# A change to a kernel

A Trainium2 kernel in raw Bass. Each change is traced through the code before it is run; then its result is given, and at the end why.

## The inputs

From the reference program:

~~~python
D_MODEL = 2048
BATCH = 1
SEQ = 256
DEPTH = 1
DEC_BATCH = 8
DEC_SEQ = 1
PAST_LEN = 2048
PAGE_SIZE = 128
D_MIX = D_MODEL
D_HGRN = D_MIX // 2
HGRN_DK = 128
HGRN_DV = 128
HGRN_HEADS = D_HGRN // HGRN_DV
D_FORGET = HGRN_HEADS * HGRN_DK
D_POOL = D_MIX - D_HGRN
POOL_WINDOWS = (2, 4, 8, 16)
N_POOL = len(POOL_WINDOWS)
D_PG = D_POOL // N_POOL
POOL_BUF = max(POOL_WINDOWS) - 1
D_IN = 2 * D_FORGET + 2 * D_HGRN + D_POOL
D_FF = -(-(8 * D_MODEL) // (3 * 256)) * 256
PLE_DIM = 256
CHUNK = 16
EPS = 1e-6
kernel_name = "hymba_hgrn2_multiscale_pool_decoder"
_drawn_inputs = setup_inputs
def setup_inputs(seed: int = 0) -> dict:
    key = jax.random.key(seed)
    ks = jax.random.split(key, 20)
    f32 = jnp.float32
    def nrm(k, shape, scale):
        return jax.random.normal(k, shape, f32) * scale
    def gain(k, shape):
        return 1.0 + 0.02 * jax.random.normal(k, shape, f32)
    return {
        'x_prompt': nrm(ks[0], (BATCH, SEQ, D_MODEL), 1.0),
        'x_sample': nrm(ks[1], (DEC_BATCH, DEC_SEQ, D_MODEL), 1.0),
        'state_hgrn': nrm(ks[2], (DEPTH, DEC_BATCH, HGRN_HEADS, HGRN_DK, HGRN_DV), 0.5),
        'state_pool': nrm(ks[3], (DEPTH, DEC_BATCH, POOL_BUF, D_POOL), 1.0),
        'p_prompt': nrm(ks[4], (DEPTH, BATCH, SEQ, PLE_DIM), 1.0),
        'p_sample': nrm(ks[5], (DEPTH, DEC_BATCH, DEC_SEQ, PLE_DIM), 1.0),
        'g_mix': gain(ks[6], (DEPTH, D_MODEL)),
        'w_in': nrm(ks[7], (DEPTH, D_MODEL, D_IN), D_MODEL ** -0.5),
        'lb_logits': nrm(ks[8], (DEPTH, D_FORGET), 0.5),
        'g_head': gain(ks[9], (DEPTH, HGRN_DV)),
        'w_pool': nrm(ks[10], (DEPTH, N_POOL, D_PG, D_PG), D_PG ** -0.5),
        'pool_scale': gain(ks[11], (DEPTH, D_POOL)),
        'w_out': nrm(ks[12], (DEPTH, D_MIX, D_MODEL), D_MIX ** -0.5),
        'g_ffn': gain(ks[13], (DEPTH, D_MODEL)),
        'w_gate_up': nrm(ks[14], (DEPTH, D_MODEL, 2 * D_FF), D_MODEL ** -0.5),
        'w_down': nrm(ks[15], (DEPTH, D_FF, D_MODEL), D_FF ** -0.5),
        'w_ple': nrm(ks[16], (DEPTH, PLE_DIM, D_MODEL), PLE_DIM ** -0.5),
        'g_ple': gain(ks[17], (DEPTH, D_MODEL)),
        'w_ple_gate': nrm(ks[18], (DEPTH, D_MODEL, D_MODEL), D_MODEL ** -0.5),
        'g_final': gain(ks[19], (D_MODEL,)),
    }
def setup_inputs(seed=0):
    import zlib
    import numpy as np
    out = dict(_drawn_inputs(seed))
    spreads = {}
    factors = {'g_head': 7.106, 'pool_scale': 5.444, 'g_ffn': 4.746, 'g_ple': 7.438, 'g_final': 2.91}
    for name, (base, spread) in spreads.items():
        noise = np.random.default_rng([zlib.crc32(name.encode()), seed]).standard_normal(out[name].shape)
        drawn = base * np.exp(spread * noise) if base else spread * noise
        out[name] = __import__('jax').numpy.asarray(drawn.astype(out[name].dtype))
    for name, factor in factors.items():
        out[name] = (out[name] * factor).astype(out[name].dtype)
    return out
~~~

## The kernel

This version passes the check below. Parts that the changes do not touch are left out, as marked.

~~~python
from contextlib import ExitStack
import numpy as np
import concourse.bass as bass
from concourse import mybir
ALU = mybir.AluOpType
ACT = mybir.ActivationFunctionType
F32 = mybir.dt.float32
F16 = mybir.dt.float16
U8 = mybir.dt.uint8
P = 128
D = 2048
KT = D // P
SEQ = 256
NSAMP = 8
TOK = SEQ + NSAMP
HEADS = 8
# ... lines 17 to 26 left out
COLS = 512
BLOCK_KT = 2
TPG = COLS // P
RAW_SLOTS = 4
HL_SLOTS = 8
AHEAD = 4
# ... lines 33 to 50 left out
    def __init__(self, prev, groups, bpg, closed=False, vstep=None, after_pad=0, dmas=1,
                 narrow=False, by_block=False, tpg=TPG):
        self.dmas, self.narrow = dmas, narrow
        self.groups, self.bpg, self.closed, self.after_pad = groups, bpg, closed, after_pad
# ... lines 55 to 97 left out
for _ in range(OUT_GROUPS - 1):
# ... lines 99 to 101 left out
for _ in range(OUT_GROUPS):
# ... lines 103 to 106 left out
S_DOWN = Stage(S_FFN, D // 256, FT // 4, vstep=FT // 4 + 1, by_block=True, tpg=2)
S_GATE = Stage(S_DOWN, 4, 8, after_pad=1, narrow=True)
# ... lines 109 to 112 left out
IN_KIND = ("q", "f", "v", "q", "f", "v", "g", "g", "u", "u")
IN_HALF = (0, 0, 0, 1, 1, 1, 0, 1, 0, 1)
IN_GATED = (0, 1, 3, 4, 6, 7)
IN_BLOCKS = S_IN.b_end
# ... lines 117 to 123 left out
X_TURN_AT, X_LOAD_AT, PT_AT, CONST_AT = 42, 16, 16, 8
# ... lines 125 to 146 left out
JOBS = [("xs", "dve"), ("xq", "dve"), ("vec", "dve")]
JOBS += [(f"n1_{k}", "dve") for k in range(KT)]
for _b in range(MIX_END):
    if _b == PT_AT:
        JOBS += [(f"pt_{k}", "dve") for k in range(2)]
    for _c in range(QUADS):
# ... lines 153 to 163 left out
        elif _r in (20, 21):
            JOBS += [(f"o_{2 * _c + _r - 20}", "act")]
        elif _r == 22:
            JOBS += [(f"sf_{_c}", "act")]
    for _p in range(PAIRS):
        _r = _b - SAMPLE_AT[_p]
        if _r == 0:
            JOBS += [(f"kv_{_p}", "act")]
        elif _r in (2, 4):
            JOBS += [(f"ou_{_p}_{_r - 2 + j}", "dve") for j in range(2)]
        elif _r == 10:
            JOBS += [(f"os_{_p}", "dve")]
    if _b == BUF_AT:
        JOBS += [("sb", "dve")]
    if _b in U_LAST_AT:
        JOBS += [(f"ut_{U_LAST_AT.index(_b)}", "act")]
    if _b == OSS_AT:
        JOBS += [("oss", "dve")]
    if _b in O_MIX_AT:
# ... lines 183 to 191 stand in the diff
LATE_COLS, LAST_COLS = slice(P, TOK), slice(0, P)
SUMS_BEHIND, LAST_TURNS_BEHIND, JOBS_BEHIND = 30, 8, 6
JOB = {name: n for n, (name, _) in enumerate(JOBS)}
JOB_BANKS = 4
MASKS = P + 2 * (P - 2)
def job_value(name):
    return JOB[name] + 1
def drained_value(n):
    return sum(e == JOBS[n][1] for _, e in JOBS[:n + 1])
def drain_of(name):
    return JOBS[JOB[name]][1], drained_value(JOB[name])
def build(nc, io):
    with ExitStack() as ctx:
        def sb(name, shape, dt=F32):
            return ctx.enter_context(nc.sbuf_tensor(name, shape, dt))
        def sem(name):
            return ctx.enter_context(nc.semaphore(name))
        raw = sb("raw", [P, RAW_SLOTS, BLOCK_KT * COLS])
        hl = sb("hl", [P, 2, HL_SLOTS * BLOCK_KT * COLS], F16)
# ... lines 211 to 214 left out
        big = sb("big", [P, 6 * HEADS * TOK])
        hid = sb("hid", [P, KT * TOK])
        n_hi = nrm[:, 0:KT * TOK // 2].bitcast(F16).rearrange("p (k t) -> p k t", t=TOK)
        n_lo = nrm[:, KT * TOK // 2:].bitcast(F16).rearrange("p (k t) -> p k t", t=TOK)
# ... lines 219 to 223 left out
        h_all = hid[:, :].rearrange("p (k t) -> p k t", t=TOK)
# ... lines 225 to 229 left out
        def part(n):
            return big[:, n * HEADS * TOK:(n + 1) * HEADS * TOK].rearrange("p (h t) -> p h t", t=TOK)
# ... lines 232 to 234 left out
        ff_hi = big[:, 0:FFW].bitcast(F16).rearrange("p (k t) -> p k t", t=TOK)
        ff_lo = big[:, FFW:2 * FFW].bitcast(F16).rearrange("p (k t) -> p k t", t=TOK)
        xn_tok = big[:, 0:2 * D].rearrange("p (a d) -> p a d", a=2)
        ple_tok = big[:, 3 * D:3 * D + 2 * PLE].rearrange("p (a d) -> p a d", a=2)
        ple_smp = big[0:NSAMP, 3 * D + 2 * PLE:3 * D + 3 * PLE]
        vec_rows = big[0:NVEC, 3 * D + 3 * PLE:3 * D + 3 * PLE + P]
        junk = big[:, 4 * D:5 * D]
        masks_f = big[:, 5 * D:5 * D + MASKS]
        spare = xe[:, KT * TOK:]
        comb = spare[:, 0:2 * TOK]
        comb2 = comb.rearrange("p (a t) -> p a t", a=2)
        u2 = spare[:, 2 * TOK:2 * TOK + HALF_T]
# ... lines 247 to 252 stand in the diff
        scores = mix[:, 0:1024].rearrange("p (a h t) -> p a h t", a=2, h=4)
        k_end16 = mix[:, 1536:2560].bitcast(F16).rearrange("p (n h a d) -> p n h a d", n=2, h=4, a=2)
        v16 = mix[:, 2560:3584].bitcast(F16).rearrange("p (n h a v) -> p n h a v", n=2, h=4, a=2)
        sc16 = xe[:, 4160:5696].bitcast(F16).rearrange("p (n a h t) -> p n a h t", n=2, a=3, h=4)
        kv_smp = xe[:, 0:512].bitcast(F16).rearrange("p (s h j d) -> p s h j d", s=2, h=2, j=2)
# ... lines 258 to 280 left out
        ident = sb("ident", [P, P])
# ... lines 282 to 328 left out
        landed = [sem(f"landed{s}") for s in range(RAW_SLOTS)]
        hi_done, lo_done, used = sem("hi_done"), sem("lo_done"), sem("used")
        acc_done, acc_free = sem("acc_done"), sem("acc_free")
        gate_ready = sem("gate_ready")
        job_done = sem("job_done")
        drained = {"act": sem("drained_act"), "dve": sem("drained_dve")}
        x_in = [sem("x_in0"), sem("x_in1"), sem("x_in_smp")]
        id_in, c_in, v_in, p_in, buf_in = sem("id_in"), sem("c_in"), sem("v_in"), sem("p_in"), sem("buf_in")
        state_in = [sem("state_in0"), sem("state_in1")]
        state_out = [sem("state_out0"), sem("state_out1")]
        stored, buf_stored = sem("stored"), sem("buf_stored")
        const_ready, idle_ready, xq_ready, ns_ready = sem("const_ready"), sem("idle_ready"), sem("xq_ready"), sem("ns_ready")
        xs_ready, ns_hi = sem("xs_ready"), sem("ns_hi")
        x_blk_in, masks_ready, x_ready = sem("x_blk_in"), sem("masks_ready"), sem("x_ready")
        sq_ready, mean_ready, rstd_ready, xn_ready = sem("sq_ready"), sem("mean_ready"), sem("rstd_ready"), sem("xn_ready")
        n_hi_ready, n_ready, n_odd = sem("n_hi_ready"), sem("n_ready"), sem("n_odd")
        q16_ready, s_hi_ready, s_lo_ready = sem("q16_ready"), sem("s_hi_ready"), sem("s_lo_ready")
        lev_ready, tot_ready, zero_ready = sem("lev_ready"), sem("tot_ready"), sem("zero_ready")
        tok_hi, sc_ready = sem("tok_hi"), sem("sc_ready")
        sf_out = sem("sf_out")
        pool_ready, pd_hi_ready, pd_ready = sem("pool_ready"), sem("pd_hi_ready"), sem("pd_ready")
        mix_tmp, mix_hi, mix_ready = sem("mix_tmp"), sem("mix_hi"), sem("mix_ready")
        chain = sem("chain")
        esum_ready, hsq_ready, diag_ready = sem("esum_ready"), sem("hsq_ready"), sem("diag_ready")
# ... lines 353 to 358 stand in the diff
        t_ready, sum_ready, p1_ready, up_chain, ff_hi_ready = (
            sem(n) for n in ("t_ready", "sum_ready", "p1_ready", "up_chain", "ff_hi_ready"))
        down_sums, down_p1, h_ready, nh_ready = (sem(n) for n in ("down_sums", "down_p1", "h_ready", "nh_ready"))
        half_done = sem("half_done")
        named = {"used": used, "acc_done": acc_done}
        def ntmp(k):
            return (a32, tg32)[k % 4 // 2][:, k % 2, :]
        def y_bank(eng, name):
            eng.wait_ge(job_done, job_value(name))
            return wrk[:, JOB[name] % JOB_BANKS, :]
        def y_cols(c):
            return slice(Y_GROUPS[c][0] * P, (Y_GROUPS[c][-1] + 1) * P)
        def late_bank(n, cols):
            return n if cols is LATE_COLS else n - LATE_TILES[0]
        def wait_tile(eng, st, i, n, j=0):
            name, value = st.tile_done(i, n, j)
            eng.wait_ge(named[name], value)
        def rows(ap):
            return ap.rearrange("o (k p) n -> p (o k) n", p=P)
        w_in, w_out, w_ple, w_down, w_gate = (rows(io[n]) for n in ("w_in", "w_out", "w_ple", "w_down", "w_ple_gate"))
        w_gu = io["w_gate_up"].rearrange("o (k p) (s n) -> p (o k) s n", p=P, s=2)
        w_pool = io["w_pool"].rearrange("o g (k p) n -> p (o g) k n", p=P)
        block = ctx.enter_context(nc.Block())
        @block.sync
        def _(sp):
            def load(st, i, j, src, first=False):
                if not first:
                    sp.wait_ge(lo_done, st.block(i, j) - st.raw_before(i, j) + 1)
                s = st.raw_slot(j)
                dst = raw[:, s, :]
                if st.dmas == 2:
                    dst = dst.rearrange("p (k s n) -> p k s n", k=BLOCK_KT, s=2)
                    for half in range(2):
                        sp.dma_start(dst[:, :, half, :], src[:, :, half, :]).then_inc(landed[s], 16)
                    return
                if len(src.shape) == 3:
                    dst = dst.rearrange("p (k n) -> p k n", k=src.shape[1])
                elif len(src.shape) == 4:
                    dst = dst.rearrange("p (g k n) -> p g k n", g=src.shape[1], k=src.shape[2])
                sp.dma_start(dst, src).then_inc(landed[s], 16)
            def std(w):
                return lambda i, j: w[:, 2 * j:2 * j + 2, bass.ds(i * COLS, COLS)]
# ... lines 401 to 404 left out
            sp.dma_start(x_tok[:, 0, :], io["x_prompt"][0, 0:P, :]).then_inc(x_in[0], 16)
            sp.dma_start(x_tok[:, 1, :], io["x_prompt"][0, P:SEQ, :]).then_inc(x_in[1], 16)
# ... lines 407 to 415 left out
            for i, st in enumerate(S_OUT_P):
                for j in range(4):
                    load(st, 0, j, std(w_out)(i, 4 + j))
            for j in range(4):
                load(S_PLE, 0, j, w_ple[:, :, j * COLS:(j + 1) * COLS])
            for j in range(8):
                load(S_FFN0, 0, j, w_gu[:, 2 * j:2 * j + 2, :, 0:256])
            with sp.Fori(0, S_FFN.groups) as i:
                for j in range(8):
                    load(S_FFN, i, j, gate_up(i, j))
            with sp.Fori(0, S_DOWN.groups) as i:
                for j in range(S_DOWN.bpg):
                    load(S_DOWN, i, j, w_down[:, 4 * j:4 * j + 4, bass.ds(i * 256, 256)])
            for j in range(8):
                load(S_GATE, 0, j, std(w_gate)(0, j))
            with sp.Fori(1, S_GATE.groups - 1) as i:
                for j in range(8):
                    load(S_GATE, i, j, std(w_gate)(i, j))
            for j in range(8):
                load(S_GATE, S_GATE.groups - 1, j, one_tile(w_gate)(S_GATE.groups - 1, j))
            sp.wait_ge(y_scaled, 1)
            sp.dma_start(io["y_prompt"][0, P:SEQ, 0:Y_EARLY], y_tok[:, 1, 0:Y_EARLY]).then_inc(stored, 16)
            sp.wait_ge(y_scaled, 2)
            sp.wait_ge(drained["act"], drain_of("yp_3_1")[1])
            sp.dma_start(io["y_prompt"][0, P:SEQ, Y_EARLY:], y_tok[:, 1, Y_EARLY:]).then_inc(stored, 16)
            sp.wait_ge(drained["act"], drain_of("yq")[1])
            sp.dma_start(io["y_sample"].rearrange("b o (k d) -> (b o k) d", d=P), y_smp).then_inc(stored, 16)
            for n, cols in enumerate((slice(0, Y_CUT), slice(Y_CUT, Y_LATE))):
                sp.wait_ge(y_scaled, 3 + n)
                sp.dma_start(io["y_prompt"][0, 0:P, cols], y_tok[:, 0, cols]).then_inc(stored, 16)
            sp.wait_ge(stored, 16 * 6)
            sp.wait_ge(buf_stored, 16 * 3)
            sp.wait_ge(sf_out, 16 * QUADS)
            sp.wait_ge(state_out[0], 16 * PAIRS)
            sp.wait_ge(state_out[1], 16 * PAIRS)
        @block.gpsimd
        def _(pool):
# ... lines 453 to 455 left out
            for name, n in VEC_ROWS:
                at = VEC_AT[name][0]
                src = io[name].rearrange("a (k p) -> (a k) p", p=P) if name != "g_final" else \
                    io[name].rearrange("(k p) -> k p", p=P)
                pool.dma_start(vec_rows[at:at + n, :], src).then_inc(v_in, 16)
# ... lines 461 to 465 left out
            pool.wait_ge(drained["dve"], drain_of(f"n1_{KT - 1}")[1])
# ... lines 467 to 472 left out
            def x_blocks(ns):
                for n in ns:
                    m, q = n // 4, n % 4
                    pool.wait_ge(lo_done, X_LOAD_AT + AHEAD + 2 * n // 3)
                    src = io["x_prompt"][0, 32 * m:32 * m + 32, :].rearrange("r (k q f) -> r k q f", q=4, f=32)
                    pool.dma_start(x_blk[32 * q:32 * q + 32, :, 32 * m:32 * m + 32], src[:, :, q, :]).then_inc(x_blk_in, 16)
# ... lines 479 to 484 left out
            for p in range(PAIRS):
                for h in (2 * p, 2 * p + 1):
                    pool.wait_ge(drained["dve"], drain_of(f"ou_{p}_3")[1])
# ... lines 488 to 496 left out
                if p == 1:
                    pool.wait_ge(job_done, job_value("sb"))
                    nc.gpsimd.memset(kv_wide[1], 0.0).then_inc(zero_ready, 1)
                    pool.dma_start(io["new_pool_sample"][0, :, 0:POOL_BUF - 1, :], io["state_pool"][0, :, 1:POOL_BUF, :])\
                        .then_inc(buf_stored, 16)
            pool.wait_ge(drained["act"], drain_of("ut_1")[1])
            pool.dma_start(io["new_pool_prompt"][0, 0, :, :], u_last[0:POOL_BUF, :]).then_inc(buf_stored, 16)
            pool.dma_start(io["new_pool_sample"][0, :, POOL_BUF - 1, :], u_last[POOL_BUF:, :]).then_inc(buf_stored, 16)
            for k in range(1, KT, 2):
# ... lines 506 to 511 stand in the diff
                act.wait_ge(landed[st.raw_slot(j)], 16 * st.landed(i, j))
                b = st.block(i, j)
                if not (isinstance(b, int) and b < HL_SLOTS):
                    act.wait_ge(used, b - st.hl_before(i, j) + 1)
                nc.scalar.activation(hi[:, st.hl_slot(j, half), :], raw[:, st.raw_slot(j), :], ACT.Copy,
# ... lines 517 to 529 left out
            def group(st, i, evac, nxt=None, between=None, done=AHEAD, late=0):
                for j in range(done, st.bpg):
                    split(st, i, j)
                    if between and j == AHEAD + 1:
                        between()
                if nxt is None:
                    for j in range(AHEAD - late):
                        split(st, i + 1, j)
                else:
                    for j in range(min(AHEAD, nxt.bpg)):
                        split(nxt, 0, j)
                evac()
                for j in range(AHEAD - late, AHEAD):
                    split(st, i + 1, j)
            def wait_job(name):
                act.wait_ge(job_done, job_value(name))
            act.dma_start(ident[:], io["c_ident"]).then_inc(id_in, 16)
# ... lines 547 to 559 left out
            def x_scaled(c):
                cols = slice(c * COLS, (c + 1) * COLS)
                nc.scalar.activation(xn_tok[:, 1, cols], x_tok[:, 1, cols], ACT.Copy, scale=rs10[:, 1:2]).then_inc(xn_act, 1)
            x_scaled(0)
            act.wait_ge(xs_ready, 1)
            nc.scalar.activation(n_hi[:, :, SEQ:TOK], xs_n, ACT.Copy).then_inc(ns_hi, 1)
# ... lines 566 to 579 left out
            def evict_in(i):
# ... lines 581 to 585 left out
                dst = v_all if IN_KIND[i] == "v" else u_all
                for n in range(TPG):
                    wait_tile(act, S_IN, i, n)
                    if IN_KIND[i] == "v":
# ... lines 590 to 592 left out
                        nc.scalar.activation(smp, acc[:, n, SEQ:TOK], ACT.Copy, scale=C_N).then_inc(acc_free, 1)
# ... lines 594 to 596 left out
            def pack_keys(c, l):
                if l == 0:
                    act.wait_ge(acc_free, TPG * (3 * c + 2))
                    if c:
                        wait_job(f"lv_{c - 1}_{LEVELS - 2}")
                        act.wait_ge(drained["act"], drain_of(f"o_{2 * c - 1}")[1])
                else:
                    act.wait_ge(lev_ready, 16 * c + 2 * l + 1)
                    wait_job(f"lv_{c}_{l - 1}")
                k = k_all[:, 4 * c:4 * c + 4, 0:SEQ].rearrange("p h (a n s k) -> p a h n s k", a=2, s=2, k=1 << l)
                to = k_pack.rearrange("p h (n s k) -> p h n s k", s=2, k=1 << l)
# ... lines 608 to 610 left out
            def quad_part(c, r):
                if r in range(0, 14, 2):
                    pack_keys(c, r // 2)
                if r in (9, 11):
                    name = f"vt_{2 * c + (r - 9) // 2}"
                    wait_job(name)
                    nc.scalar.activation(v16[:, 0, r - 9:r - 7], wrk[:, JOB[name] % JOB_BANKS, :]
                                         .rearrange("p (h a v) -> p h a v", h=2, a=2), ACT.Copy, scale=TSCALE).then_inc(tok_hi, 1)
                elif r == 16:
                    wait_job(f"cr_{c}")
                    nc.scalar.activation(sc16[:, 0, 2], wrk[:, JOB[f"cr_{c}"] % JOB_BANKS, :]
                                         .rearrange("p (h t) -> p h t", h=4), ACT.Copy, scale=TSCALE).then_inc(tok_hi, 1)
                elif r == 17:
                    act.wait_ge(drained["dve"], drain_of(f"lv_{c}_{LEVELS - 2}")[1])
                    nc.scalar.activation(sc16[:, 0, 0:2], scores, ACT.Copy, scale=TSCALE).then_inc(tok_hi, 1)
                elif r in (18, 19):
                    name = f"ks_{2 * c + r - 18}"
                    wait_job(name)
                    nc.scalar.activation(k_end16[:, 0, 2 * r - 36:2 * r - 34], wrk[:, JOB[name] % JOB_BANKS, :]
                                         .rearrange("p (h a v) -> p h a v", h=2, a=2), ACT.Copy, scale=TSCALE).then_inc(tok_hi, 1)
                elif r in (20, 21):
                    p = 2 * c + r - 20
                    wait_job(f"o_{p}")
                    if p:
                        act.wait_ge(drained["act"], drain_of(f"o_{p - 1}")[1])
# ... lines 636 to 650 left out
            def sample_part(p, r):
# ... lines 652 to 658 left out
                elif r in (5, 6):
                    h = 2 * p + r - 5
                    act.wait_ge(drained["dve"], drain_of(f"ou_{p}_3")[1])
                    if p:
                        wait_job(f"os_{p - 1}")
                    nc.scalar.activation(s_hi[h % 2], state[:, h % 2], ACT.Copy).then_inc(s_hi_ready, 1)
# ... lines 665 to 674 left out
            def square_h(i):
                for n in range(TPG):
                    act.wait_ge(acc_free, S_OUT_P[i].tile(0, n) + 1)
                    act.wait_ge(out_chain, i * TPG + (n + 1))
                    nc.scalar.activation(gate_t[:, n, :], h_all[:, i * TPG + n, :], ACT.Square).then_inc(hsq_ready, 1)
            for b in range(MIX_END):
# ... lines 681 to 693 left out
                if b in U_LAST_AT:
                    n = U_LAST_AT.index(b)
                    wait_job(f"ut_{n}")
                    nc.scalar.activation(u_last[:, n * 512:(n + 1) * 512],
                                         wrk[0:POOL_BUF + NSAMP, JOB[f"ut_{n}"] % JOB_BANKS, :], ACT.Copy)\
                        .then_inc(drained["act"], 1)
                if b == PD_HI_AT:
                    act.wait_ge(pool_ready, len(WINDOWS))
                    act.wait_ge(pd_ready, 1)
                    nc.scalar.activation(pd_hi, pd_all, ACT.Copy, scale=NSCALE).then_inc(pd_hi_ready, 1)
# ... lines 704 to 714 left out
            for j in range(4):
# ... lines 716 to 724 left out
                for k in ((), range(0, 2), range(2, 6), range(6, KT))[j]:
# ... lines 726 to 728 left out
                    nc.scalar.activation(n_hi[:, k, :], ntmp(k), ACT.Copy).then_inc(n_hi_ready, 1)
# ... lines 730 to 735 left out
            def ff_high(i):
                act.wait_ge(ffn_chain, i + 1)
                nc.scalar.activation(ff_hi[:, bass.ds(i * 2, 2), :], a32[:], ACT.Copy).then_inc(ff_hi_ready, 1)
            def ffn_group(i, nxt, i_nxt):
# ... lines 740 to 749 left out
                nc.scalar.activation(comb[:, 0:HALF_T], banks[1].p1, ACT.Copy).then_inc(p1_ready, 1)
# ... lines 751 to 753 left out
            def next_high(i):
                act.wait_ge(h_ready, i + 1)
                at = bass.ds(i * 2, 2)
                nc.scalar.activation(n_hi[:, at, :], h_all[:, at, :], ACT.Copy, scale=HSCALE).then_inc(nh_ready, 1)
            def down_group(i, half, nxt, first=False):
# ... lines 759 to 772 left out
                if not first:
                    act.wait_ge(used, S_DOWN.block(i, S_DOWN.bpg - 1) + (1 if nxt is S_DOWN else 0))
                    nc.scalar.activation(comb[:, 0:HALF_T], banks[half].p1, ACT.Copy).then_inc(down_p1, 1)
            down_group(0, 0, S_DOWN, first=True)
            down_group(1, 1, S_DOWN)
            with act.Fori(1, S_DOWN.groups // 2 - 1) as i:
                down_group(i * 2, 0, S_DOWN)
                down_group(i * 2 + 1, 1, S_DOWN)
            down_group(S_DOWN.groups - 2, 0, S_DOWN)
            down_group(S_DOWN.groups - 1, 1, S_GATE)
            act.wait_ge(e_ready, KT)
            group(S_GATE, 0, lambda: gates(S_GATE, 0, range(TPG), C_H), between=lambda: next_high(S_DOWN.groups - 1))
# ... lines 785 to 806 stand in the diff
            nc.scalar.activation(rs[:, 1:3], rs[:, 1:3], ACT.Sqrt).then_inc(rstd_ready, 1)
            late_sigmoid(2, LAST_COLS, 3)
            act.wait_ge(rs_final, 1)
            nc.scalar.activation(y_tok[:, 1, Y_LATE:], y_bank(act, "yp_3_1"), ACT.Copy, scale=rs[:, 1:2])\
                .then_inc(drained["act"], 1)
            nc.scalar.activation(y_smp, y_bank(act, "yq")[:, 0:P], ACT.Copy, scale=rs[:, 2:3]).then_inc(drained["act"], 1)
# ... lines 813 to 816 left out
            nc.scalar.activation(y_tok[:, 0, Y_LATE:], y_bank(act, "yp_3_0"), ACT.Copy, scale=rs[:, 0:1])\
                .then_inc(drained["act"], 1)
            act.wait_ge(drained["act"], drain_of("yp_3_0")[1])
            act.dma_start(io["y_prompt"][0, 0:P, Y_LATE:], y_tok[:, 0, Y_LATE:]).then_inc(stored, 16)
        @block.vector
        def _(dve):
            links = [0]
            stt, ts, tt = nc.vector.scalar_tensor_tensor, nc.vector.tensor_scalar, nc.vector.tensor_tensor
            def link(ins):
                if isinstance(ins, str):
                    dve.wait_ge(drained["dve"], drain_of(ins)[1])
# ... lines 828 to 835 left out
            def group(st, i, evac, nxt=None, between=None, done=AHEAD, late=0):
                later = [(st, i, j) for j in range(done, st.bpg)]
                later += [(st, i + 1, j) for j in range(AHEAD - late)] if nxt is None else \
                    [(nxt, 0, j) for j in range(min(AHEAD, nxt.bpg))]
                for n, s in enumerate(later):
                    split(*s)
                    if between:
                        between(n)
                evac()
                for j in range(AHEAD - late, AHEAD):
                    split(st, i + 1, j)
            def wait_job(name):
                dve.wait_ge(job_done, job_value(name))
# ... lines 849 to 852 left out
            def token_rstd(name, n):
                ts(ss[:, 0:2], bank(name)[:, 0:2], 1.0 / D, EPS, ALU.mult, ALU.add)
                link(drain(ts(ss[0:NSAMP, 2:3], bank(name)[0:NSAMP, 2:3], 1.0 / D, EPS, ALU.mult, ALU.add), name))
# ... lines 856 to 858 left out
            def rstd_row(name, n):
                link(drain(ts(h_sq, bank(name)[:, 0:TOK], 1.0 / D, EPS, ALU.mult, ALU.add), name))
# ... lines 861 to 863 left out
            def drain(ins, name):
                ins.then_inc(drained["dve"], 1)
                return name
# ... lines 867 to 880 left out
            link(drain(nc.vector.tensor_copy(x_s, bank("xs")[:, 0:KT * NSAMP].rearrange("p (k b) -> p k b", b=NSAMP)), "xs"))
# ... lines 882 to 885 left out
            drain(ts(ss10[:, 2:], bank("xq")[:, 0:NSAMP], 1.0 / D, EPS, ALU.mult, ALU.add), "xq")
# ... lines 887 to 889 left out
            dve.wait_ge(drained["dve"], drain_of("xq")[1])
            nc.vector.reciprocal(rs10, ss10).then_inc(mean_ready, 1)
            wait_job("vec")
            drain(nc.vector.tensor_copy(vec[:], bank("vec")[:, 0:NVEC]), "vec")
            dve.wait_ge(drained["dve"], drain_of("vec")[1])
# ... lines 895 to 915 left out
            tt(n_lo[:, :, SEQ:TOK], xs_n, n_hi[:, :, SEQ:TOK], ALU.subtract).then_inc(ns_ready, 1)
            for k in range(KT):
# ... lines 918 to 924 left out
                drain(stt(n_lo[:, k, 0:SEQ], bank(f"n1_{k}")[:, 0:SEQ], gm8[:, k:k + 1], n_hi[:, k, 0:SEQ],
# ... lines 926 to 1006 left out
            def sample_halves(c):
# ... lines 1008 to 1013 left out
                src = [x[:, hs, SEQ:TOK].unsqueeze(3).to_broadcast([P, 4, NSAMP, 2]) for x in (k_all, v_all)]
# ... lines 1015 to 1025 left out
            def take_scores(c, l):
                name = f"lv_{c}_{l}"
                dve.wait_ge(drained["dve"], drain_of(f"lv_{c}_{l - 1}" if l else f"dg_{c}_1")[1])
                src = bank(name).rearrange("p (h a k) -> p a h k", h=4, a=2)
# ... lines 1030 to 1088 left out
            def window(g):
# ... lines 1090 to 1093 left out
                dst = win[0]
# ... lines 1095 to 1097 left out
                while m < w:
                    last, dst = dst, win[n % 2]
# ... lines 1100 to 1148 left out
            for b in range(MIX_END):
# ... lines 1150 to 1224 left out
                if b in range(X_TURN_AT, X_TURN_AT + KT // 2):
                    ks = slice(2 * (b - X_TURN_AT), 2 * (b - X_TURN_AT) + 2)
# ... lines 1227 to 1292 left out
            def token_sums(t, x, f):
                r11, r21, r12, r22 = quarters(x)
                t1, t3, t2, t4 = (t[:, :, k] for k in range(4))
                dst, x, y, op = ((t1, r12, r11, ALU.subtract), (t3, r12, r22, ALU.add), (t2, t1, r22, ALU.add),
# ... lines 1297 to 1392 left out
            def next_low(i):
                dve.wait_ge(nh_ready, i + 1)
                at = bass.ds(i * 2, 2)
                stt(n_lo[:, at, :], h_all[:, at, :], HSCALE, n_hi[:, at, :], ALU.mult, ALU.subtract).then_inc(n_ready, 2)
# ... lines 1397 to 1489 left out
            def gate_tile(i, n, summed=True):
                dve.wait_ge(gate_ready, i * TPG + (SIG_GATE + n + 1))
                h = tile_of(h_all, i, n)
                stt(tg32[:, 0, :], gate_t[:, n, :], one(g_ple, i, n), tile_of(e_all, i, n),
                    ALU.mult, ALU.mult).then_inc(acc_free, 1)
                dve.wait_ge(acc_free, S_GATE.tile(i, n) + 1)
# ... lines 1496 to 1501 left out
            def evac_gate(i):
                for n in range(TPG):
                    gate_tile(i, n)
            at, n = VEC_AT["g_ple"]
            g_ple = vec[:, at:at + n]
            gf = VEC_AT["g_final"][0]
            g_fin = vec[:, gf:gf + KT]
            def gained(i, ns=range(TPG)):
                for n in ns:
# ... lines 1511 to 1524 stand in the diff
                stt(t, gate_t[:, n, cols], one(g_ple, last_gate, n), tile_of(e_all, last_gate, n)[:, cols],
                    ALU.mult, ALU.mult).then_inc(tail_chain, 1)
                dve.wait_ge(tail_chain, at + 1)
                tt(h, h, t, ALU.add).then_inc(tail_chain, 1)
# ... lines 1529 to 1533 left out
            def late_gain(n, toks):
                h = tile_of(h_all, last_gate, n)[:, toks]
                ts(h, h, one(g_fin, last_gate, n), None, ALU.mult).then_inc(hg_part, 1)
            def late_rstd(name, at, n, cols, value):
                v, r = ss[:, cols], rs[:, cols]
                wait_job(name)
                link(drain(ts(v, bank(name)[:, 0:n], 1.0 / D, EPS, ALU.mult, ALU.add), name))
                nc.vector.reciprocal(r, v).then_inc(mean_ready, 1)
                dve.wait_ge(rstd_ready, at)
                newton(r, v, rt[:, 0:n]).then_inc(rs_final, 1)
                dve.wait_ge(rs_final, value)
            def scaled(a, cols):
                ts(y_tok[:, a, cols], y_tok[:, a, cols], rs[:, a:a + 1], None, ALU.mult).then_inc(y_scaled, 1)
# ... lines 1547 to 1561 stand in the diff
            dve.wait_ge(tail_chain, 7)
            both = [x[:, SEQ:TOK].unsqueeze(2).to_broadcast([P, NSAMP, KT]) for x in (h_ssq, h_sq)]
            tt(smp_sums.rearrange("p (b k) -> p b k", k=KT), both[0], both[1], ALU.add).then_inc(tail_chain, 1)
            late_gain(2, slice(P, SEQ))
            dve.wait_ge(tail_chain, 6)
            late_gain(3, slice(P, SEQ))
# ... lines 1568 to 1574 stand in the diff
            late_gain(2, LAST_COLS)
# ... lines 1576 to 1582 stand in the diff
        def _(pe):
            mm = nc.tensor.matmul
            def first_block(small):
                for kk in range(BLOCK_KT):
                    pe.wait_ge(drained["dve"], drain_of(f"n1_{kk}")[1])
                    for n in range(TPG):
                        out, cols = acc[:, n, 0:TOK], slice(kk * COLS + n * P, kk * COLS + (n + 1) * P)
                        mm(out, hi[:, 0, cols], n_hi[:, kk, :], start=kk == 0, stop=False)
                        mm(out, hi[:, 0, cols], n_lo[:, kk, :], start=False, stop=False)
                        last = mm(out, lo[:, 0, cols], n_hi[:, kk, :], start=False, stop=False)
# ... lines 1593 to 1595 left out
                for _ in small:
                    pass
            def stream(st, i, x_hi, x_lo, ready=None, layout=None, sigmoid_frees=False, woven=None, blocks=None):
                for j in range(blocks or st.bpg):
                    pe.wait_ge(lo_done, st.block(i, j) + 1)
                    if ready:
                        ready(j)
                    small = woven(j) if woven else iter(())
                    narrow = st.one_tile(i)
                    if st is S_IN and j == 0 and i == 0:
                        first_block(small)
                        continue
                    for n in (j // 2,) if narrow else range(TPG):
                        if j == 0 or st.closed or (narrow and j % 2 == 0):
                            t = st.tile(i, n, j)
                            if st is S_IN and IN_KIND[i - 1] == "f":
                                pe.wait_ge(gate_ready, TPG * IN_GATED.index(i - 1) + n + 1)
                            elif sigmoid_frees:
                                pe.wait_ge(gate_ready, t - (S_GATE.t0 - SIG_GATE) - (TPG - 1))
                            elif not (isinstance(t, int) and t < TPG):
                                pe.wait_ge(acc_free, t - (TPG - 1))
                        out = acc[:, n, 0:TOK]
                        for kk in range(8 if narrow else BLOCK_KT):
                            at, kt = layout(j, n, kk) if layout else (kk * COLS + n * P, BLOCK_KT * j + kk)
                            if narrow:
                                at, kt = kk * P, 8 * (j % 2) + kk
                            wh = hi[:, st.hl_slot(j), at:at + P]
                            wl = lo[:, st.hl_slot(j), at:at + P]
                            first = kk == 0 and (j == 0 or st.closed)
                            final = kk == BLOCK_KT - 1 and (j == st.bpg - 1 or st.closed)
                            if narrow:
                                first, final = kk == 0 and j % 2 == 0, kk == 7 and j % 2 == 1
                            mm(out, wh, x_hi[:, kt, :], start=first, stop=False)
                            next(small, None)
                            mm(out, wh, x_lo[:, kt, :], start=False, stop=False)
                            next(small, None)
                            last = mm(out, wl, x_hi[:, kt, :], start=False, stop=final)
                            if narrow:
                                if kk == 7:
                                    last.then_inc(used, 1)
                            elif kk == BLOCK_KT - 1:
                                if n == TPG - 1:
                                    last.then_inc(used, 1)
                                elif final:
                                    last.then_inc(acc_done, 1)
                            next(small, None)
                    for _ in small:
                        pass
# ... lines 1644 to 1647 left out
            def job(name):
                n = JOB[name]
                if n >= JOB_BANKS:
                    pe.wait_ge(drained[JOBS[n - JOB_BANKS][1]], drained_value(n - JOB_BANKS))
                return wrk[:, n % JOB_BANKS, :]
# ... lines 1653 to 1663 left out
            last.then_inc(job_done, 1)
# ... lines 1665 to 1667 left out
            mm(job("xq")[:, 0:NSAMP], ones[:], xs_ssq, start=True, stop=True).then_inc(job_done, 1)
            idle_matmuls(IDLE_MMS[2])
            pe.wait_ge(v_in, 16 * len(VEC_ROWS))
            nc.tensor.transpose(job("vec")[:, 0:NVEC], vec_rows, ident[0:NVEC, 0:NVEC]).then_inc(job_done, 1)
# ... lines 1672 to 1676 left out
            def n_features(k):
# ... lines 1678 to 1683 left out
                nc.tensor.transpose(out[:, P:SEQ], xn_tok[:, 1, k * P:(k + 1) * P], ident[:]).then_inc(job_done, 1)
# ... lines 1685 to 1688 left out
            def first_ready(j):
                if j == 0:
                    pe.wait_ge(ns_ready, 1)
                else:
                    pe.wait_ge(drained["dve"], drain_of(f"n1_{2 * j + 1}")[1])
# ... lines 1694 to 1698 left out
            def ple_features():
# ... lines 1700 to 1705 left out
                for k, out in enumerate(outs):
                    nc.tensor.transpose(out[:, SEQ:TOK], ple_smp[:, k * P:(k + 1) * P], ident[0:NSAMP, 0:NSAMP])\
                        .then_inc(job_done, 1)
# ... lines 1709 to 1780 left out
            def pair_out(p):
# ... lines 1782 to 1784 left out
                for h in range(2):
                    hq = 2 * (p % 2) + h
                    for q, parts in enumerate(((0,), (2, 1))):
                        dst = out[:, (2 * h + q) * P:(2 * h + q + 1) * P]
# ... lines 1789 to 1888 left out
            def out_ready(j):
                if j == 0:
                    pe.wait_ge(drained["dve"], drain_of("ot_1")[1])
                    pe.wait_ge(mix_ready, 2)
                if j == 2:
                    pe.wait_ge(drained["dve"], drain_of(f"ot_{PAIRS - 1}")[1])
            for i, st in enumerate(S_OUT_O):
# ... lines 1896 to 1899 left out
                stream(st, 0, m_hi, m_lo, ready=out_ready if i == 0 else None,
                       woven=lambda j: behind(JOBS_BEHIND, in_jobs(IN_BLOCKS + 4 * i + j)))
# ... lines 1902 to 1904 left out
            def token_sums(name, summed, value):
# ... lines 1906 to 1910 left out
                last.then_inc(job_done, 1)
            def sum_h(j):
                if j == 1:
                    token_sums("hs", out_chain, TPG + KT)
                if j == 2:
# ... lines 1916 to 1918 left out
                    mm(out[:, SEQ:TOK], ones[0:NSAMP, :], diag_smp, start=True, stop=True).then_inc(job_done, 1)
# ... lines 1920 to 1975 left out
            mm(out[:, 0:TOK], ones[:], e_ssq, start=True, stop=True).then_inc(job_done, 1)
# ... lines 1977 to 2011 left out
            down_group(0, 0, plain=True)
            down_group(1, 1)
            with pe.Fori(1, S_DOWN.groups // 2 - 1) as i:
                down_group(i * 2, 0)
# ... lines 2016 to 2037 stand in the diff
                for j in (2 * n, 2 * n + 1):
                    pe.wait_ge(lo_done, S_GATE.block(last_gate, j) + 1)
                    for kk in range(8):
                        kt, slot = 8 * (j % 2) + kk, S_GATE.hl_slot(j)
                        wh, wl = hi[:, slot, kk * P:(kk + 1) * P], lo[:, slot, kk * P:(kk + 1) * P]
                        begin = j == 2 * n and kk == 0
                        end = j == 2 * n + 1 and kk == 7
                        mm(out, wh, n_hi[:, kt, cols], start=begin, stop=False)
                        next(small, None)
                        mm(out, wh, n_lo[:, kt, cols], start=False, stop=False)
                        next(small, None)
                        last = mm(out, wl, n_hi[:, kt, cols], start=False, stop=end)
                        if not end:
                            next(small, None)
                last.then_inc(tail_acc, 1)
                for _ in small:
                    pass
            def late_sums():
                out = job("ya")
                pe.wait_ge(tail_chain, 8)
                for src in (h_ssq, h_sq):
                    mm(out[:, 0:1], src[:, P:SEQ], ones[:, 0:1], start=src is h_ssq, stop=src is h_sq)
                mm(out[:, 1:2], smp_sums, ones[:, 0:1], start=True, stop=True).then_inc(job_done, 1)
                yield
                out = job("yp_3_1")
                for n, k in enumerate(range(12, 16)):
                    if k >= 14:
                        pe.wait_ge(hg_part, k - 13)
                    last = nc.tensor.transpose(out[:, n * P:(n + 1) * P], h_all[:, k, P:SEQ], ident[:])
                    if k == 15:
                        last.then_inc(job_done, 1)
                    yield
# ... lines 2070 to 2076 stand in the diff
            def last_turns(ks):
                for k in ks:
                    last = nc.tensor.transpose(turns[:, (k - 12) * P:(k - 11) * P], h_all[:, k, 0:P], ident[:])
                    if k == 15:
                        last.then_inc(job_done, 1)
                    yield
            pe.wait_ge(hg_ready, KT - 2)
            late_pass(3, LAST_COLS, behind(LAST_TURNS_BEHIND, last_turns((12, 13))))
# ... lines 2085 to 2087 left out
            for _ in last_turns((14,)):
                pass
            pe.wait_ge(tail_chain, 15)
            mm(sums[:, 0:1], h_sq[:, LAST_COLS], ones[:, 0:1], start=False, stop=True).then_inc(job_done, 1)
            pe.wait_ge(hg_part, 5)
            for _ in last_turns((15,)):
# ... lines 2094 to 2116 left out
def kernel(**inputs):
# ... lines 2118 to 2122 left out
    for name, a in given.items():
        arrays[f"in_{name}_dram"] = a
        io[name] = nc.dram_tensor(f"in_{name}_dram", a.shape, mybir.dt.from_np(a.dtype), kind="ExternalInput").ap()
    for name, shape in _OUTS:
        io[name] = nc.dram_tensor(f"out_{name}_dram", shape, F32, kind="ExternalOutput").ap()
# ... lines 2128 to 2130 left out
~~~

## The check

Each version is built for the chip and then run in the instruction-level simulator with its race detector on. The run must end, and the outputs must be finite and agree with the reference within bounds. A version can fail by a data race, a semaphore race, a deadlock, NaN or inf, wrong values, a read of memory that it has not written, or a refusal by the build. The simulator fills memory that was never written with NaN and refuses most reads of bytes that still belong to an earlier tile. The race detector takes semaphore waits and drains, with what follows from them, as order. Queue order serves between TensorE's matmuls and transposes, except in the row-tile case below; on another engine it does not order a compute instruction's write after an earlier compute instruction's read, whatever the distance. It also counts as data races, when nothing orders them, two engines on one PSUM bank and 32-partition quadrant, reads included; two matmuls from different row tiles of one tiling mode into one bank and quadrant; and two Pool instructions in which different Q7 cores both read or both write the same 16 partitions, the cores being counted from each operand's start partition. A wait on an engine's compute instruction covers its earlier compute instructions. Most reads of SBUF or PSUM bytes last written under another tensor's name are refused, padding included.

## Change 1, to the kernel above

~~~diff
--- before.py
+++ after.py
@@ -183,9 +183,6 @@
         JOBS += [(f"ot_{O_MIX_AT.index(_b)}", "dve")]
 JOBS += [("hs", "dve"), ("hb", "dve"), ("es", "dve")]
 Y_GROUPS = (range(0, 4), range(4, 8), range(8, 12))
-Y_AT = (1, 3, 5)
-for _c in range(3):
-    JOBS += [(f"yp_{_c}_0", "dve"), (f"yp_{_c}_1", "act")]
 JOBS += [("ya", "dve"), ("yp_3_1", "act"), ("yq", "act"), ("yb", "dve"), ("yp_3_0", "act")]
 Y_LATE, Y_CUT, Y_EARLY = 12 * P, 6 * P, 8 * P
 LATE_TILES = (2, 3)
@@ -247,6 +244,8 @@
         e_sq, e_ssq = (spare[:, 660 + n * TOK:660 + (n + 1) * TOK] for n in range(2))
         x_blk = big[:, 4 * HEADS * TOK:4 * HEADS * TOK + KT * SEQ].rearrange("p (k t) -> p k t", t=SEQ)
         y_tok = big[:, 0:2 * D].rearrange("p (a d) -> p a d", a=2)
+        y_blk = big[:, 5 * D // 2:5 * D // 2 + 12 * SEQ].rearrange("p (c m k f) -> p c m k f", c=3, m=8, f=32)
+        y_rows = nc.dram_tensor("y_rows", (3, 32, 8, COLS), F32, kind="Internal").ap()
         h_smp, y_smp = (big[:, 2 * D + n * P:2 * D + (n + 1) * P] for n in range(2))
         pd_hi = big[:, 0:HEADS * TOK // 2].bitcast(F16).rearrange("p (k t) -> p k t", t=TOK)
         pd_lo = big[:, HEADS * TOK // 2:HEADS * TOK].bitcast(F16).rearrange("p (k t) -> p k t", t=TOK)
@@ -353,6 +352,7 @@
         out_chain, ffn_chain, down_chain, gate_chain = (sem(n) for n in ("out_chain", "ffn_chain", "down_chain", "gate_chain"))
         e_rstd, e_ready, osq_ready, kv4_ready, xn_bc, rs_final = sem("e_rstd"), sem("e_ready"), sem("osq_ready"), sem("kv4_ready"), sem("xn_bc"), sem("rs_final")
         y_scaled = sem("y_scaled")
+        y_turned, y_out, y_in = sem("y_turned"), sem("y_out"), sem("y_in")
         tail_acc, tail_sig, tail_chain, hg_part = sem("tail_acc"), sem("tail_sig"), sem("tail_chain"), sem("hg_part")
         rs0_ready, xn_act, packed = sem("rs0_ready"), sem("xn_act"), sem("packed")
         ff_ready, hg_ready, xn_o = sem("ff_ready"), sem("hg_ready"), sem("xn_o")
@@ -506,6 +506,16 @@
                 pool.wait_ge(n_hi_ready, KT + k + 1)
                 pool.wait_ge(xn_ready, X_SCALED + k + 1)
                 nc.gpsimd.tensor_tensor(n_lo[:, k, :], ntmp(k), n_hi[:, k, :], ALU.subtract).then_inc(n_odd, 1)
+            for c in range(len(Y_GROUPS)):
+                pool.wait_ge(y_turned, 2 * (c + 1))
+                for q in range(4):
+                    dst = y_rows[c].rearrange("r m (k q f) -> q r (m k) f", q=4, f=32)[q]
+                    src = y_blk[32 * q:32 * q + 32, c].rearrange("r m k f -> r (m k) f")
+                    pool.dma_start(dst, src).then_inc(y_out, 16)
+                pool.wait_ge(y_out, 16 * 4 * (c + 1))
+                for a in range(2):
+                    src = y_rows[c, :, 4 * a:4 * a + 4, :].rearrange("r m d -> m r d")
+                    pool.dma_start(y_tok[:, a, y_cols(c)].rearrange("(m r) d -> m r d", m=4), src).then_inc(y_in, 16)
         @block.scalar
         def _(act):
             def split(st, i, j, half=0):
@@ -785,22 +795,16 @@
             with act.Fori(1, S_GATE.groups - 1) as i:
                 group(S_GATE, i, lambda: gates(S_GATE, i, range(TPG), C_H, reuse=True))
             last = S_GATE.groups - 1
-            def y_taken(c):
-                nc.scalar.activation(y_tok[:, 1, y_cols(c)], y_bank(act, f"yp_{c}_1")[:, 0:len(Y_GROUPS[c]) * P], ACT.Copy)\
-                    .then_inc(drained["act"], 1)
             def late_sigmoid(n, cols, value):
                 act.wait_ge(tail_acc, value)
                 src = acc[:, late_bank(n, cols), cols]
                 nc.scalar.activation(gate_t[:, n, cols], src, ACT.Sigmoid, scale=C_H).then_inc(tail_sig, 1)
             split(S_GATE, last, 4)
             split(S_GATE, last, 5)
-            y_taken(0)
             gates(S_GATE, last, (0,), C_H, reuse=True)
             split(S_GATE, last, 6)
             split(S_GATE, last, 7)
-            y_taken(1)
             gates(S_GATE, last, (1,), C_H, reuse=True)
-            y_taken(2)
             late_sigmoid(2, LATE_COLS, 1)
             late_sigmoid(3, LATE_COLS, 2)
             act.wait_ge(mean_ready, 6)
@@ -1511,14 +1515,17 @@
                     dve.wait_ge(gate_chain, (i * TPG + n) * 3 + 2)
                     h = tile_of(h_all, i, n)[:, 0:SEQ]
                     ts(h, h, one(g_fin, i, n), None, ALU.mult).then_inc(hg_ready, 1)
+            def turned(c):
+                for n in range(2):
+                    dve.wait_ge(hg_ready, c * TPG + (2 * n + 2))
+                    of = h_all[:, c * TPG + 2 * n:c * TPG + 2 * n + 2, 0:SEQ].rearrange("p k (m f) -> p k m f", f=32)
+                    to = y_blk[:, c, :, 2 * n:2 * n + 2, :].rearrange("p m k f -> p k m f")
+                    nc.vector.transpose(to, of).then_inc(y_turned, 1)
             group(S_GATE, 0, lambda: (dve.wait_ge(e_ready, KT), evac_gate(0)),
                   between=lambda n: next_low(S_DOWN.groups - 1) if n == 1 else None)
-            with dve.Fori(1, S_GATE.groups - 1) as i:
-                group(S_GATE, i, lambda: evac_gate(i), between=lambda n: gained(i - 1) if n == 5 else None)
+            for i in range(1, S_GATE.groups - 1):
+                group(S_GATE, i, lambda: evac_gate(i), between=lambda n: (gained(i - 1), turned(i - 1)) if n == 5 else None)
             last_gate = S_GATE.groups - 1
-            def y_taken(c):
-                n = len(Y_GROUPS[c]) * P
-                drain(nc.vector.tensor_copy(y_tok[:, 0, y_cols(c)], y_bank(dve, f"yp_{c}_0")[:, 0:n]), f"yp_{c}_0")
             def late_tile(n, cols, sig, at, summed):
                 dve.wait_ge(tail_sig, sig)
                 h, t, sq = tile_of(h_all, last_gate, n)[:, cols], tg32[:, 0, cols], h_sq[:, cols]
@@ -1547,15 +1554,13 @@
             split(S_GATE, last_gate, 4)
             gained(last_gate - 1)
             split(S_GATE, last_gate, 5)
-            y_taken(0)
+            turned(last_gate - 1)
             gate_tile(last_gate, 0)
             split(S_GATE, last_gate, 6)
             split(S_GATE, last_gate, 7)
             gained(last_gate, (0,))
-            y_taken(1)
             gate_tile(last_gate, 1)
             gained(last_gate, (1,))
-            y_taken(2)
             dve.wait_ge(gate_chain, (last_gate * TPG + 2) * 3)
             late_tile(2, LATE_COLS, 1, 0, True)
             late_tile(3, LATE_COLS, 2, 4, False)
@@ -1568,7 +1573,7 @@
             tt(h_smp.rearrange("p (b k) -> p b k", k=KT), h_all[:, :, SEQ:TOK].rearrange("p k b -> p b k"),
                g_fin.unsqueeze(1).to_broadcast([P, NSAMP, KT]), ALU.mult).then_inc(hg_part, 1)
             late_rstd("ya", 7, 2, slice(1, 3), 1)
-            dve.wait_ge(drained["act"], drain_of("yp_2_1")[1])
+            dve.wait_ge(y_in, 16 * 2 * len(Y_GROUPS))
             scaled(1, slice(0, Y_EARLY))
             scaled(1, slice(Y_EARLY, Y_LATE))
             late_tile(2, LAST_COLS, 3, 8, True)
@@ -1576,7 +1581,6 @@
             late_tile(3, LAST_COLS, 4, 12, False)
             late_gain(3, LAST_COLS)
             late_rstd("yb", 8, 1, slice(0, 1), 2)
-            dve.wait_ge(drained["dve"], drain_of("yp_2_0")[1])
             scaled(0, slice(0, Y_CUT))
             scaled(0, slice(Y_CUT, Y_LATE))
         @block.tensor
@@ -2016,22 +2020,11 @@
                 down_group(i * 2 + 1, 1)
             down_group(S_DOWN.groups - 2, 0)
             down_group(S_DOWN.groups - 1, 1, final=True)
-            def y_transposes(c):
-                ks = Y_GROUPS[c]
-                pe.wait_ge(hg_ready, ks[-1] + 1)
-                for a in range(2):
-                    out = job(f"yp_{c}_{a}")
-                    for n, k in enumerate(ks):
-                        last = nc.tensor.transpose(out[:, n * P:(n + 1) * P], h_all[:, k, a * P:(a + 1) * P], ident[:])
-                        if k == ks[-1]:
-                            last.then_inc(job_done, 1)
-                        yield
             stream(S_GATE, 0, n_hi, n_lo, ready=lambda j: pe.wait_ge(n_ready, KT // 2 + 2 * j + 2))
             with pe.Fori(1, S_GATE.groups - 1) as i:
                 stream(S_GATE, i, n_hi, n_lo, sigmoid_frees=True)
             last_gate = S_GATE.groups - 1
-            stream(S_GATE, last_gate, n_hi, n_lo, sigmoid_frees=True, blocks=2 * LATE_TILES[0],
-                   woven=lambda j: y_transposes(Y_AT.index(j)) if j in Y_AT else iter(()))
+            stream(S_GATE, last_gate, n_hi, n_lo, sigmoid_frees=True, blocks=2 * LATE_TILES[0])
             def late_pass(n, cols, small):
                 out = acc[:, late_bank(n, cols), cols]
                 pe.wait_ge(gate_ready, SIG_GATE + last_gate * TPG + (n + 1 - TPG if cols is LATE_COLS else n - 1))
@@ -2070,7 +2063,7 @@
                 pe.wait_ge(hg_part, 3)
                 nc.tensor.transpose(job("yq")[:, 0:P], h_smp, ident[:]).then_inc(job_done, 1)
                 yield
-            late_pass(2, LATE_COLS, y_transposes(2))
+            late_pass(2, LATE_COLS, iter(()))
             late_pass(3, LATE_COLS, iter(()))
             late_pass(2, LAST_COLS, behind(SUMS_BEHIND, late_sums()))
             sums, turns = job("yb"), job("yp_3_0")
~~~

### Trace

1. The hunks, in order.
- JOBS: drops six jobs `yp_0_0` to `yp_2_1` and `Y_AT`. Every later job number falls by 6, so its `wrk` bank moves by two (`JOB_BANKS = 4`).
- Views: `y_blk` in `big`, columns 5120 to 8192; `y_rows`, an Internal DRAM tensor (3, 32, 8, 512).
- Semaphores `y_turned`, `y_out`, `y_in`.
- Pool: per c, four stores `y_blk` -> `y_rows`, a wait, two loads `y_rows` -> `y_tok`.
- ACT: three `y_taken` go.
- DVE: `turned(c)`; the `Fori` over groups 1 and 2 is unrolled; `y_taken` goes; the waits before `scaled` become one `y_in` wait.
- PE: `y_transposes` and its weaving go.

2. Shapes of `y_blk`. 12*256 = 3072 = 3*8*4*32, so k = 4. `of` is h_all[:, two k, 0:256], seen as [128, 2, 8, 32]; `to` is [128, 2, 8, 32] with steps 32, 128, 1. Both are fp32 in SBUF with three free dims. The Trainium skill gives the Vector transpose as independent 32x32 blocks. Block (q, k, m) therefore gives y_blk[32q+r, c, m, k, f] = h(feature 128k+32q+f, token 32m+r). The innermost run is exactly 32 elements on both sides, so a block never straddles k or m.

3. The stores. `"r m (k q f) -> q r (m k) f"` with k = 4: m steps 512 and k steps 128, so (m k) merges with 4*128 = 512. Index q leaves [32, 32, 32], and the source is [32, 32, 32] on partitions 32q to 32q+31. It lands as y_rows[c, r, m, 128k+32q+f], the feature-in-group index. The four q cover all 512 columns without overlap. Each element is written once.

4. The loads. Source `y_rows[c, :, 4a:4a+4, :]` as m r d is [4, 32, 512], steps 512, 4096, 1. The destination is `y_tok[:, a, y_cols(c)].rearrange("(m r) d -> m r d", m=4)`, partitions 32m+r. Token 128a+32m+r is the row wanted there, so the flat reading gives the right value.
Question: is the destination addressed that way? Dim 0 steps 32 partitions and dim 1 steps one. The Trainium skill's DMA rules say a non-leading dim stepping whole partitions mis-addresses on the SBUF side, because partitions come from dim 0 alone. As written it matches that warning; a row of `big` is 12672 elements, or 50688 bytes, so 32 such steps would leave the partition. However, these two dims are adjacent and collapse exactly (32 rows = 32*1 row) into one dim of 128, unlike the `(k p) f -> p k f` example. Whether the builder collapses them is not printed. This stays an open risk.

5. Orders on Pool. `turned` gives y_turned 2, 4, 6; Pool waits 2, 4, 6. The stores make y_out 64 per c; the waits are 64, 128, 192, and the next four stores are issued only after the previous wait. No early increment can fill a count. The loads follow the full count, so the DRAM write is ordered before the read. y_in reaches 6*16 = 96, and DVE waits `16 * 2 * len(Y_GROUPS)` = 96, the complete total.

6. `turned` against `gained`. Trip i=1: gained(0) makes hg_ready 4; turned(0) waits 2 and 4. Trip i=2: gained(1) makes 8; waits 6 and 8. Afterwards gained(2) makes 12; turned(2) waits 10 and 12. The in-place products are complete before the transpose reads them. `between` has eight splits in `later`, so n == 5 occurs. The lambda's i is used at once. h_all tokens 0 to 255 of k < 12 have no printed later writer.

7. Reuse of `big`. Columns 5120 to 8192 hold parts of `ff_hi` and `ff_lo`, read by the down matmuls. turned(0) comes after group 0's gate evacuation. That follows gate matmuls of the same TensorE stream; a completion wait on them covers the earlier down matmuls. Pool's writes to `y_tok` (0 to 4096) inherit that through y_turned. `h_smp` and `y_smp` occupy 4096 to 4352, disjoint from y_blk. Group c's block is disjoint from group c+1's, so DMA reads and DVE writes do not meet. ACT's writes to y_tok use columns from 1536 on; the loads stop at 1536.

8. The unrolled DVE loop. Groups are 0 to 3, and the loop covers 1 and 2. In group 2, splits for group 3 blocks 0 to 3 now see an integer 3 rather than an expression. The printed tail already calls `split(S_GATE, last_gate, 4)` with an integer. ACT's printed split takes a whole raw slot. DVE's split body is left out. ACT and PE keep their loops with the same counts.

9. Job renumbering. The tail is now hs, hb, es, ya, yp_3_1, yq, yb, yp_3_0. Four-back waits: yp_3_1 on hs, yq on hb, yb on es, yp_3_0 on ya. The first three are old DVE drains. ya is drained in `late_rstd("ya", ...)`, ahead of `late_tile(2, LAST_COLS, ...)`, and its input is issued by `late_sums` before PE asks for `job("yp_3_0")`. No cycle. `drain_of` recomputes both engines' totals. The accumulating `yb` and the transposes of `yp_3_0` still sit in neighbouring, distinct banks, so a transpose clears no bits of the sum.

10. Earlier users of the `wrk` banks. `late_sums` waits `tail_chain` 8 before touching ya's bank, after DVE has passed all down-stage work and consumed ACT's p1 copies. The lost transposes guarded nothing further in the printed lines. `pe.wait_ge(hg_ready, KT - 2)` wants 14: 12 plus gained(last, 0) and (1) supply it.

11. Removed waits before `scaled`. scaled(1, ...) reads columns 0 to 1535 of half 1 after y_in 96. scaled(0, ...) is later on DVE and its loads are in the same 96. SP's stores wait on y_scaled, unchanged. DVE's y_in wait needs only Pool, which needs only y_turned, already issued. It cannot lock.

12. Weighing. Semaphore totals, orders, data layout and bank rotation all close. The riskiest access is the load into y_tok with partitions split over two dims: were it taken literally, the first failure would be an access outside the row or wrong rows. The pair collapses to a plain 128-partition dim, and its flat meaning is right; its contents are closed by `dve.wait_ge(y_in, 16 * 2 * len(Y_GROUPS))`. A pass is the likelier forecast, with that doubt kept.

Verdict before the run: it passes the check (chance of passing: 64 in 100).

### Result

The version was refused by the build.

~~~text
AssertionError: Cannot rearrange SBTensorHandle or PSumTensorHandle across different partitions
  line 2121, in kernel: build(nc, io)
  line 451, in build: @block.gpsimd
  line 518, in _: pool.dma_start(y_tok[:, a, y_cols(c)].rearrange("(m r) d -> m r d", m=4), src).then_inc(y_in, 16)
~~~

## Why change 1 failed

Another version passed the same check. Against the failing version (the hunks that bear on the fault; 3 others are left out):

~~~diff
--- before.py
+++ after.py
@@ -378,6 +379,16 @@
         w_in, w_out, w_ple, w_down, w_gate = (rows(io[n]) for n in ("w_in", "w_out", "w_ple", "w_down", "w_ple_gate"))
         w_gu = io["w_gate_up"].rearrange("o (k p) (s n) -> p (o k) s n", p=P, s=2)
         w_pool = io["w_pool"].rearrange("o g (k p) n -> p (o g) k n", p=P)
+        def y_turns(queue, c):
+            queue.wait_ge(y_turned, 2 * (c + 1))
+            for q in range(4):
+                dst = y_rows[c].rearrange("r m (k q f) -> q r (m k) f", q=4, f=32)[q]
+                src = y_blk[32 * q:32 * q + 32, c].rearrange("r m k f -> r (m k) f")
+                queue.dma_start(dst, src).then_inc(y_out[c], 16)
+            queue.wait_ge(y_out[c], 16 * 4)
+            for a in range(2):
+                for m in range(4):
+                    queue.dma_start(y_tok[32 * m:32 * m + 32, a, y_cols(c)], y_rows[c, :, 4 * a + m, :]).then_inc(y_in[c], 16)
         block = ctx.enter_context(nc.Block())
         @block.sync
         def _(sp):
@@ -506,16 +518,8 @@
                 pool.wait_ge(n_hi_ready, KT + k + 1)
                 pool.wait_ge(xn_ready, X_SCALED + k + 1)
                 nc.gpsimd.tensor_tensor(n_lo[:, k, :], ntmp(k), n_hi[:, k, :], ALU.subtract).then_inc(n_odd, 1)
-            for c in range(len(Y_GROUPS)):
-                pool.wait_ge(y_turned, 2 * (c + 1))
-                for q in range(4):
-                    dst = y_rows[c].rearrange("r m (k q f) -> q r (m k) f", q=4, f=32)[q]
-                    src = y_blk[32 * q:32 * q + 32, c].rearrange("r m k f -> r (m k) f")
-                    pool.dma_start(dst, src).then_inc(y_out, 16)
-                pool.wait_ge(y_out, 16 * 4 * (c + 1))
-                for a in range(2):
-                    src = y_rows[c, :, 4 * a:4 * a + 4, :].rearrange("r m d -> m r d")
-                    pool.dma_start(y_tok[:, a, y_cols(c)].rearrange("(m r) d -> m r d", m=4), src).then_inc(y_in, 16)
+            for c in range(len(Y_GROUPS) - 1):
+                y_turns(pool, c)
         @block.scalar
         def _(act):
             def split(st, i, j, half=0):
~~~

The operand `y_tok[:, a, y_cols(c)].rearrange("(m r) d -> m r d", m=4)` is an SBUF view whose dim 0 is the 128 partitions. The pattern splits that dim into m = 4 and r = 32. The builder asserts "Cannot rearrange SBTensorHandle or PSumTensorHandle across different partitions", at the `pool.dma_start` line, while the first view is being made.

The deciding rule comes from the message: `rearrange` may not regroup the partition dim of an `SBTensorHandle` or `PSumTensorHandle`. Whether m step 32 and r step 1 would merge back into 128 rows never comes into play, because the rearranged view itself is refused. The Trainium skill's DMA rule, that the partition comes from dim 0 only and blocking belongs in separate DMAs or on the DRAM side, points the same way.

In the passing version `y_turns` replaces the split by eight loads per c, `y_tok[32 * m:32 * m + 32, a, y_cols(c)]` from `y_rows[c, :, 4 * a + m, :]`. Each has 32 partitions in dim 0 and the same flat meaning, so this is a cure. Eight loads bring `y_in[c]` to 16 * 8 = 128 per group; the wait on it is not in the printed hunks. Taking the last group off `pool` (its new place is not in the printed hunks) and giving each group its own semaphores do not bear on the refusal.

On a chip. The build refuses this version, so no program exists and nothing reaches a chip.

The trace in hindsight. Step 4 had the right line and the right warning, computed partitions `32m+r`, then set the warning aside because the two dims "collapse exactly". It asked whether the builder would collapse them and left that open. Step 12 turned the open question into a fact: "The pair collapses to a plain 128-partition dim". No printed line supports that, and the question came too late, since the `rearrange` must succeed first.

The printed code gave evidence before the run. Splits such as `"o (k p) n -> p (o k) n"` and `"(k p) -> k p"` are applied to `io` tensors in DRAM. The printed on-chip views keep `p` whole as the first dim. Where blocks of 32 partitions are needed, the code slices and issues separate DMAs: `x_blk[32 * q:32 * q + 32, :, 32 * m:32 * m + 32]`, and the change's own `y_blk[32 * q:32 * q + 32, c]`.

The counts recheck: 64 stores' increments per group, 96 for six loads, and the four-back job chain.

To carry over. When a change reshapes the on-chip side of a DMA, check that `rearrange` leaves dim 0, the partitions, unsplit. A split of partitions into blocks needs slices and separate DMAs, or a DRAM-side view, even when the split dims look as if they would merge back exactly.
